# A change to a kernel

A Trainium2 kernel in raw Bass. Each change is traced through the code before it is run; then its result is given, and at the end why.

## The inputs

From the reference program:

~~~python
D_MODEL = 1024
BATCH = 1
SEQ = 1024
DEPTH = 1
DEC_BATCH = 1
DEC_SEQ = 32
PAST_LEN = 256
CHUNK = 64
Q_BLOCK = 128
SB_HEADS = 8
SB_HEAD_DIM = 64
SB_WIDTH = SB_HEADS * SB_HEAD_DIM
MLA_HEADS = 8
MLA_NOPE_DIM = 64
MLA_ROPE_DIM = 32
MLA_V_DIM = 64
MLA_Q_LORA = 384
MLA_KV_LORA = 256
MLA_WIDTH = MLA_HEADS * MLA_V_DIM
ROPE_THETA = 10000.0
PEER_HEADS = 8
PEER_N_KEYS = 128
PEER_N_EXPERTS = PEER_N_KEYS * PEER_N_KEYS
PEER_TOPK = 16
PEER_KEY_DIM = 256
PEER_HALF = PEER_KEY_DIM // 2
PEER_BLOCK = 128
ALPHA = (2.0 * DEPTH) ** 0.25
BETA = (8.0 * DEPTH) ** -0.25
EPS = 1e-5
NEG_INF = -1e30
IN_SIZES = (SB_WIDTH, SB_WIDTH, SB_WIDTH, MLA_Q_LORA, MLA_KV_LORA, MLA_ROPE_DIM, D_MODEL, D_MODEL)
IN_SPLITS = tuple(int(s) for s in np.cumsum(IN_SIZES)[:-1])
IN_WIDTH = int(sum(IN_SIZES))
kernel_name = "hybrid_stickbreak_mla_peer_stream_step"
~~~

The reference program's inputs, by name, type and shape:

~~~text
x_prompt: float32 [1, 1024, 1024]
x_sample: float32 [1, 32, 1024]
cache_sb_k: float32 [1, 1, 256, 8, 64]
cache_sb_v: float32 [1, 1, 256, 8, 64]
cache_mla_ckv: float32 [1, 1, 256, 256]
cache_mla_kpe: float32 [1, 1, 256, 32]
w_in: float32 [1, 1024, 4256]
q_norm_g: float32 [1, 384]
w_uq: float32 [1, 384, 768]
kv_norm_g: float32 [1, 256]
w_uk: float32 [1, 256, 512]
w_uv: float32 [1, 256, 512]
w_oa: float32 [1, 512, 1024]
w_ob: float32 [1, 512, 1024]
w_out: float32 [1, 1024, 1024]
ln1_g: float32 [1, 1024]
ln1_b: float32 [1, 1024]
peer_wq: float32 [1, 1024, 2048]
peer_sub_keys: float32 [1, 8, 2, 128, 128]
peer_u: float32 [1, 16384, 1024]
peer_v: float32 [1, 16384, 1024]
ln2_g: float32 [1, 1024]
ln2_b: float32 [1, 1024]
~~~

## The kernel

This version passes the check below. Parts that the changes do not touch are left out, as marked.

~~~python
from contextlib import ExitStack
import concourse.bass as bass
from concourse import mybir
F32 = mybir.dt.float32
BF16 = mybir.dt.bfloat16
U32 = mybir.dt.uint32
ALU = mybir.AluOpType
ACT = mybir.ActivationFunctionType
AX = mybir.AxisListType.X
P = 128
D = 1024
KC = D // P
# ... lines 13 to 16 left out
HEADS, HD = 8, 64
SBW = HEADS * HD
QL, KVL, RD = 384, 256, 32
QC, VC = QL // P, KVL // P
MD = HD + RD
CHUNK = 64
PKEYS, TOPK, EXPERTS = 128, 16, 128 * 128
# ... lines 24 to 34 left out
FG = 108512
# ... lines 36 to 42 left out
    def at(self, name, offset, shape, dtype=F32):
        return self.nc.alloc_sbuf_tensor_at(name, shape, dtype, offset=self.BASE + offset)
class Group:
    def __init__(self, n, tiles):
# ... lines 47 to 49 left out
        self.at, self.width = {}, 0
        for t in tiles:
            self.at[t] = self.width
            self.width += rows_of(t)
        self.old = P * self.prompt[0]
        self.past = self.old + self.width
# ... lines 56 to 62 left out
def sems(nc, stack, *names, ids=None):
    return [stack.enter_context(nc.semaphore(n, num=None if ids is None else next(ids))) for n in names]
def banks(nc, stack, name, n):
    return [stack.enter_context(nc.psum_tensor(f"{name}{i}", [P, 512], F32)) for i in range(n)]
def hybrid_stream_step(nc, a):
# ... lines 68 to 71 left out
    a["peer_scores"] = nc.dram_tensor("peer_scores", ((TILES + 1) * HEADS, P, 2 * PKEYS), F32).ap()
    a["dense_hT"] = nc.dram_tensor("dense_hT", (P, KC, P * DENSE), F32).ap()
# ... lines 74 to 79 left out
    m["far"] = mem.at("far_mask", 2048, [P, P])
    m["eps"] = mem.at("epsilon", 2560, [P, 1])
    m["iota_u"] = mem.at("rank_iota_u", 2624, [P, TOPK], U32)
    m["iota"] = mem.at("rank_iota", 2688, [P, TOPK])
    m["token_u"] = mem.at("dense_token_u", 2752, [P, DENSE], U32)
    m["token"] = mem.at("dense_token", 2784, [P, DENSE])
    m["zero"] = mem.at("zeros", 4064, [P, 1024])
    m["dense_hT_in"] = mem.at("dense_hT", FG + 38912, [P, KC, P * DENSE])
    m["key_columns"] = [mem.at(f"key_columns{i}", FG + 51200 + 4096 * i, [P, KC, P]) for i in range(5)]
# ... lines 89 to 96 stand in the diff
        m["gate_stored"] = sems(nc, s, *[f"gate_stored{i}" for i in range(4)])
        m["h_stored"] = sems(nc, s, "h_stored_a", "h_stored_b")
        m["scores_stored"] = sems(nc, s, *[f"scores_stored{i}" for i in range(SCORE_STAGES)])
        m["keys_in"] = sems(nc, s, *[f"key_columns_in{i}" for i in range(5)])
        bg = Experts(nc, mem, s, a, m)
        spaces = [foreground(mem, g) for g in groups]
        for g in groups:
            f = spaces[g.n]
            project(nc, mem, a, m, f, g, bg, groups[:g.n])
            stick_attend(nc, mem, a, m, f, g, bg, groups[:g.n + 1])
            mla_project(nc, mem, a, m, f, g, bg)
            mla_attend(nc, mem, a, m, f, g, bg)
            merge(nc, mem, a, m, f, g, bg)
# ... lines 110 to 112 left out
def foreground(mem, g):
    n, W, at = g.n, g.width, mem.at
# ... lines 115 to 124 left out
    f["mv"] = at(f"mla_v{n}", FG + 32768, [P, g.key_tiles, SBW])
    f["mqT"] = at(f"mla_qT{n}", FG + 49152, [P, HEADS, W])
    f["obT"] = at(f"mla_outT{n}", FG + 92032, [P, 4, W])
    f["mergedT"] = at(f"mergedT{n}", FG + 24576, [P, KC, W])
    f["w_out"] = at(f"w_out{n}", FG + 36864, [P, KC, D])
    f["ln1_g"] = at(f"ln1_g{n}", FG + 69632, [P, D])
    f["ln1_b"] = at(f"ln1_b{n}", FG + 73728, [P, D])
    f["hT"] = at(f"hT{n}", FG + 86016, [P, KC, W])
    f["xT"] = at(f"xT{n}", FG + 38912, [P, KC, W])
# ... lines 134 to 141 stand in the diff
    NORM_AFTER = 10
    IDS = 192
    SLOTS, FLATS = 22, 8
# ... lines 145 to 154 stand in the diff
        self.nc, self.a, self.m = nc, a, m
        self.ring = mem.at("expert_rows", 4064, [P, self.RING, 2 * D])
        self.h = [mem.at(f"h_tile{i}", 77792 + 4096 * i, [P, D]) for i in range(2)]
        self.acc = [mem.at(f"ff_sum{i}", 85984 + 4096 * i, [P, D]) for i in range(2)]
        self.sc = [mem.at(f"expert_scores{i}", 94176 + 1024 * i, [P, 2, PKEYS]) for i in range(2)]
        at = lambda name, offset, shape, dtype=F32: mem.at(name, 96224 + offset, shape, dtype)
        self.best = at("best", 0, [P, 2, TOPK])
        self.besti = at("best_index", 128, [P, 2, TOPK], U32)
        self.pos = at("pair_position", 384, [P, TOPK], U32)
# ... lines 164 to 168 left out
        self.left = at("scores_left", 1024, [P, 2, PKEYS])
# ... lines 170 to 187 left out
        (self.fine, self.soft, self.shared, self.indexed, self.dotted, self.gelud, self.weighed, self.used, self.sum_set,
         self.step, self.log_done, self.rstd_done, self.bias_done, self.scaled, self.gained, self.y_done) = sems(
            nc, stack, "route_step", "softmax_step", "gates_ready", "index_ready", "dotted", "gelu_done", "coef_done", "place_used", "ff_sum_set",
            "y_step", "y_log", "y_rstd", "y_bias", "y_scaled", "y_gained", "y_done")
        self.got = sems(nc, stack, *[f"place_in{i}" for i in range(self.RING)])
        self.sc_in = sems(nc, stack, "expert_scores_in0", "expert_scores_in1")
        self.h_in = sems(nc, stack, *[f"h_tile_in{i}" for i in range(len(GATHERED))])
        self.y_out = sems(nc, stack, *[f"y_out{i}" for i in range(len(GATHERED))])
        self.added = sems(nc, stack, *[f"gates_added{i}" for i in range(DENSE)])
        self.lay_out()
        self.blocks = 0
        self.table = None
    def lay_out(self):
# ... lines 201 to 216 left out
        for p, (kind, _) in enumerate(self.places):
            total[p % self.RING] += 16 if kind == "row" else 32
# ... lines 219 to 222 left out
        for p, (kind, x) in enumerate(self.places):
            step = x + self.LAG if kind == "row" else self.tile_last[x] + self.LAG + self.NORM_AFTER + 1
# ... lines 225 to 239 left out
        for block, rows, batch, heads, _ in self.SHARES:
# ... lines 241 to 288 left out
    def clear_last(self, pool):
        if self.blocks >= 2:
            pool.sem_clear(self.stage_ids(self.blocks))
    def begin(self, g, stage):
        self.ids = iter(self.stage_ids(self.blocks))
        self.blocks += 1
        self.block = (g, stage)
        self.events = self.beside.get(self.block, [])
        self.at, self.last_part = {"DVE": 0, "ACT": 0}, 0
        self.table = None
    def upto(self, engine, part):
        start, end = self.at[engine], int(len(self.events) * part + 1e-6)
        self.at[engine] = max(start, end)
# ... lines 302 to 309 left out
    def act(self, part):
        for e in self.upto("ACT", self.last_part if part < 1 else 1):
            if e[0] == "rows":
                self.act_rows(self.nc.scalar, range(e[1], e[1] + e[2]))
            elif e[2] == self.SOFTMAX_AFTER:
                self.act_softmax(self.nc.scalar, e[1])
            elif e[2] == self.INDEX_AFTER:
# ... lines 317 to 354 left out
    def fetch(self, pool, p):
        kind, x = self.places[p]
        to = self.ring[:, p % self.RING, :]
        if kind == "gains":
            pool.dma_start(to[:, 0:D], self.a["ln2_g"].partition_broadcast(P)).then_inc(self.got[p % self.RING], 16)
            pool.dma_start(to[:, D:2 * D], self.a["ln2_b"].partition_broadcast(P)).then_inc(self.got[p % self.RING], 16)
# ... lines 361 to 367 left out
        pool.indirect_dma_start(to, None, self.a["experts"], bass.IndirectOffsetOnAxis(ap=index[:, k:k + 1], axis=0)
# ... lines 369 to 390 left out
    def act_softmax(self, act, r):
# ... lines 392 to 394 left out
        elif t != SAMPLE:
# ... lines 396 to 436 left out
    def act_rows(self, act, steps):
# ... lines 438 to 441 left out
        rows = [x for x in steps if x < self.n_rows]
# ... lines 443 to 445 left out
        elif rows:
# ... lines 447 to 540 left out
        before = self.count[r, n] - self.STAGE_OPS[n]
# ... lines 542 to 554 left out
    def stage(self, v, r, n):
# ... lines 556 to 589 left out
        return [v.scalar_tensor_tensor(self.expert[:], self.pick[:, 0, :], float(PKEYS), self.pick[:, 1, :], ALU.mult, ALU.add)]
    def unit_of(self, t, h):
        return self.units.index((GATHERED.index(t), t, h))
def wait_for_scores(engine, m, groups):
    units = HEADS * sum(len(tiles) for tiles in GROUPS[:groups])
    for i in range(SCORE_STAGES):
        if units:
            engine.wait_ge(m["scores_stored"][i], 16 * units // SCORE_STAGES)
def project(nc, mem, a, m, f, g, bg, earlier):
    bg.begin(g.n, "project")
    with ExitStack() as s:
        W = g.width
        xT, w = f["xT"], f["w_in"]
# ... lines 603 to 607 left out
        blocks = [(0, SBW, "q"), (SBW, SBW, "k"), (2 * SBW, SBW, "v"), (c0, QL, "c"),
                  (c0 + QL, KVL + RD, "ckr"), *[(c0 + QL + KVL + RD + 512 * i, 512, "g") for i in range(4)]]
        plan = []
        for b, (_, width, kind) in enumerate(blocks):
            if kind == "v":
                plan += [(b, "v", 0, t) for t in g.tiles]
                continue
            for j in range(width // P):
                plan.append((b, kind[0], P * j, {"c": j + QC * (kind == "ckr")}.get(kind[0], j)))
            if kind == "ckr":
                plan.append((b, "r", KVL, 0))
        N = len(plan)
        on_act = [e[1] != "r" for e in plan]
        freed_by = [sum(1 for k in range(n + 1) if on_act[k] == on_act[n]) for n in range(N)]
        gates_of = [n for n, e in enumerate(plan) if e[1] == "g"]
        acts = lambda b: sum(1 for n in range(last_of[b] + 1) if on_act[n])
        fixed_in, old_in, filled, copied, turned_by, rope_half, kpe_done, made, zeroed = sems(
            nc, s, "fixed_in", "old_keys_in", "p_filled", "p_copied", "p_turned", "p_rope_half", "kpe_done", "const_made", "zeros_set", ids=bg.ids)
        w_in = sems(nc, s, "w_in_a", "w_in_b", ids=bg.ids)
        first_w_in = sems(nc, s, "first_w_in", "rest_of_first_w_in", ids=bg.ids)
        x_in, = sems(nc, s, "x_in", ids=bg.ids)
# ... lines 629 to 634 stand in the diff
            n_old = 0
            wait_for_scores(sp, m, g.n)
            for b, (col, width, kind) in enumerate(blocks):
                if b >= 2:
                    sp.wait_ge(filled, last_of[b - 2] + 1)
                if b == 0 and g.n > 0:
                    continue
                if b == 0:
                    for x in range(width // P):
                        sp.dma_start(w[0][:, :, P * x:P * (x + 1)], w_rows[:, :, P * x:P * (x + 1)]).then_inc(first_w_in[x > 0], 16)
                        if x == 0:
# ... lines 646 to 659 stand in the diff
                        n_old += 2
                    if g.old:
                        sp.dma_start(f["kT"][:, :, 0:g.old], a["out_kT"].rearrange("(k p) t -> p k t", p=P)[:, :, 0:g.old]).then_inc(old_in, 16)
                        sp.dma_start(f["v"][:, 0:g.prompt[0], :], a["out_v"][0:g.old, :].rearrange("(k p) c -> p k c", p=P)).then_inc(old_in, 16)
                        n_old += 2
            sp.wait_ge(copied, acts(1))
            for to, at, n in g.runs:
                sp.dma_start(a["out_kT"].rearrange("(k p) t -> p k t", p=P)[:, :, at:at + n], f["kT"][:, :, g.old + to:g.old + to + n]).then_inc(m["out_stored"], 16)
            sp.wait_ge(copied, acts(2))
# ... lines 669 to 673 left out
            for to, at, n in g.runs:
                sp.dma_start(a["out_kpeT"][:, at:at + n], f["kpeT"][HD:MD, to:to + n]).then_inc(m["out_stored"], 16)
# ... lines 676 to 699 left out
                pool.tensor_copy(m["iota"][:], m["iota_u"][:]).then_inc(made, 1)
                pool.tensor_copy(m["token"][:], m["token_u"][:]).then_inc(made, 1)
                pool.wait_ge(made, 14)
                pool.wait_ge(zeroed, 1)
            bg.pool()
        @block.tensor
        def _(pe):
            seen = 0
            for n, (b, kind, col, j) in enumerate(plan):
# ... lines 709 to 715 stand in the diff
                elif n == 0:
                    pe.wait_ge(first_w_in[0], 16)
                    pe.wait_ge(x_in, 16 * len(g.runs))
                elif n == 1 and g.n == 0:
                    pe.wait_ge(first_w_in[1], 16 * (SBW // P - 1))
                if n >= NB:
                    k = n - NB
                    pe.wait_ge(copied if on_act[k] else turned_by, freed_by[k])
                out = ps[n % NB]
                for k in range(KC):
                    if kind == "v":
                        r = rows_of(j)
                        mm = nc.tensor.matmul(out[0:r, :], xT[:, k, g.at[j]:g.at[j] + r], w[b % 2][:, k, :],
                                              start=(k == 0), stop=(k == KC - 1))
                    elif kind == "r":
                        mm = nc.tensor.matmul(out[HD:HD + 2 * RD, 0:W], w[b % 2][:, k, col:col + 2 * RD], xT[:, k, :],
                                              start=(k == 0), stop=(k == KC - 1))
                    else:
                        mm = nc.tensor.matmul(out[:, 0:W], w[b % 2][:, k, col:col + P], xT[:, k, :],
                                              start=(k == 0), stop=(k == KC - 1))
                mm.then_inc(filled, 1)
        @block.vector
        def _(dve):
            for n, (b, kind, col, j) in enumerate(plan):
                if kind == "r":
                    dve.wait_ge(fixed_in, 32 * len(g.runs))
                    dve.wait_ge(filled, n + 1)
                    nc.vector.tensor_tensor(turned[HD:MD, :], ps[n % NB][HD:MD, 0:W], f["cos"][HD:MD, :], ALU.mult).then_inc(rope_half, 1)
                    nc.vector.tensor_tensor(f["kpeT"][HD:MD, :], ps[n % NB][MD:MD + RD, 0:W], f["sin"][HD:MD, :], ALU.mult).then_inc(turned_by, 1)
                    dve.wait_ge(rope_half, 1)
                    dve.wait_ge(turned_by, 1)
                    nc.vector.tensor_tensor(f["kpeT"][HD:MD, :], f["kpeT"][HD:MD, :], turned[HD:MD, :], ALU.add).then_inc(kpe_done, 1)
                bg.dve((n + 1) / N)
# ... lines 749 to 755 stand in the diff
                act.wait_ge(filled, e + 1)
                src = ps[e % NB]
                if kind == "q":
                    nc.scalar.mul(f["qT"][:, j, :], src[:, 0:W], float(HD) ** -0.5).then_inc(copied, 1)
                elif kind == "k":
                    nc.scalar.copy(f["kT"][:, j, g.old:g.old + W], src[:, 0:W]).then_inc(copied, 1)
                elif kind == "v":
                    r = rows_of(j)
                    nc.scalar.copy(f["v"][0:r, g.slot(j), :], src[0:r, :]).then_inc(copied, 1)
                elif kind == "c":
                    nc.scalar.copy(f["craw"][:, j, :], src[:, 0:W]).then_inc(copied, 1)
                else:
# ... lines 768 to 772 left out
                    for to, at, wide in g.runs:
                        act.dma_start(a["gatesT"][row:row + P, at:at + wide], gate[n % 4][:, to:to + wide]).then_inc(gate_out[n % 4], 16)
# ... lines 775 to 782 left out
def stick_attend(nc, mem, a, m, f, g, bg, upto):
    bg.begin(g.n, "stick")
    with ExitStack() as s:
# ... lines 786 to 800 left out
        Z = 6
        zb = banks(nc, s, f"log_weight_ps{g.n}_", Z)
        ob = banks(nc, s, f"stick_out_ps{g.n}_", 2)
        z_done, abs_done, exp_done, ln_done, sp_done, sp_masked, rest_done, zeroed, s_done, w_done, av_done, o_copied = sems(
            nc, s, "z_done", "abs_done", "exp_neg_abs_done", "ln_done", "sp_done", "sp_masked", "rest_done", "rest_zeroed",
            "log_weight_done", "weight_done", "av_done", "stick_o_copied", ids=bg.ids)
# ... lines 807 to 809 left out
        def scores(u):
            for x in range(4):
                for n in (2 * u, 2 * u + 1):
                    i, nq, key, rows, vt, diag, par, last = items[n]
                    at, half = g.at[i], slice(HD * par, HD * par + HD)
                    mm = nc.tensor.matmul(zb[n % Z][0:rows, nq * x:nq * (x + 1)], f["kT"][half, x, key:key + rows],
                                          f["qT"][half, x, at:at + nq], start=(x == 0), stop=(x == 3), skip_group_check=True)
                    if x == 3:
                        mm.then_inc(z_done, 1)
# ... lines 819 to 833 left out
        def values(u):
            for x in range(4):
                for n in (2 * u, 2 * u + 1):
                    i, nq, key, rows, vt, diag, par, last = items[n]
                    h, half = 2 * x + par, slice(HD * par, HD * par + HD)
                    mm = nc.tensor.matmul(ob[par][half, nq * x:nq * (x + 1)], f["v"][0:rows, vt, HD * h:HD * (h + 1)],
                                          w[n % A][0:rows, nq * x:nq * (x + 1)], start=(diag and x == 0), stop=last,
                                          skip_group_check=True)
                    if x == 3:
                        mm.then_inc(av_done, 1)
# ... lines 844 to 853 left out
        def _(pe):
            for u in range(N // 2 + 3):
# ... lines 856 to 864 left out
                if u < N // 2:
                    if u >= 3:
                        pe.wait_ge(w_done, 2 * u - 4)
                    scores(u)
# ... lines 869 to 921 left out
                        nc.vector.tensor_tensor(v3, v3, m["before"][0:rows, 0:nq].unsqueeze(1).broadcast_to([rows, 4, nq]), ALU.mult).then_inc(sp_masked, 1)
# ... lines 923 to 935 left out
def mla_project(nc, mem, a, m, f, g, bg):
    bg.begin(g.n, "mla_project")
    with ExitStack() as s:
        W, i0 = g.width, 2 * g.n
        lat = f["craw"]
        w_uq = mem.at(f"w_uq{g.n}", FG + 61440, [P, QC, HEADS * MD])
        w_uqs = mem.at(f"w_uq_swapped{g.n}", FG + 70656, [P, QC, HEADS * RD])
# ... lines 943 to 953 left out
        w_in, g_in, old_in, sq_done, ss_done, root_done, inv_done, normed, filled, copied, roped, turned, kpe_in, out_done = sems(
            nc, s, "uw_in", "gain_in", "old_mla_in", "sq_done", "ss_done", "log_done", "inv_done", "normed",
            "m_filled", "m_copied", "m_roped", "m_turned", "m_kpe", "m_out", ids=bg.ids)
        chunks = (range(QC), range(QC, QC + VC))
        squares = [(k, nn) for k in range(2) for nn in chunks[k]]
        plan = []
        for h in range(HEADS):
            if h % 4 == 0:
                plan.append(("s", h // 4, 0, W))
            plan.append(("q", h, 0, W))
        plan += [("k", x, 0, W) for x in range(HEADS // 2)]
        if g.sample:
            plan += [("p", x, 0, PAST) for x in range(HEADS // 2)]
        plan += [("v", t, g.at[t], rows_of(t)) for t in g.tiles]
        if g.sample:
            plan += [("w", x, P * x, P) for x in range(2)]
        N = len(plan)
        kinds = "".join(e[0] for e in plan)
# ... lines 972 to 978 left out
        def _(sp):
            sp.dma_start(gain[:], a["norm_gains"]).then_inc(g_in, 16)
            sp.dma_start(w_uq[:], a["w_uq"].rearrange("(k p) c -> p k c", p=P)).then_inc(w_in, 16)
            sp.dma_start(w_uqs[:], a["w_uq_swapped"].rearrange("(k p) c -> p k c", p=P)).then_inc(w_in, 16)
            sp.dma_start(w_uk[:], a["w_uk"].rearrange("(k p) c -> p k c", p=P)).then_inc(w_in, 16)
            sp.dma_start(w_uv[:], a["w_uv"].rearrange("(k p) c -> p k c", p=P)).then_inc(w_in, 16)
# ... lines 985 to 987 left out
            if g.sample:
                sp.dma_start(past[:], a["past_ckvT"].rearrange("(k p) t -> p k t", p=P)).then_inc(w_in, 16)
# ... lines 990 to 996 left out
            for to, at, n in g.runs:
                sp.dma_start(a["out_ckvT"].rearrange("(k p) t -> p k t", p=P)[:, :, at:at + n], lat[:, QC:QC + VC, to:to + n]).then_inc(out_done, 16)
# ... lines 999 to 1012 left out
        def _(pe):
# ... lines 1014 to 1017 left out
            pe.wait_ge(w_in, 64 + 16 * g.sample)
            pe.wait_ge(normed, len(squares))
            for n, (kind, j, at, width) in enumerate(plan):
                if n >= NB:
                    k = n - NB
                    if kinds[k] == "s":
                        pe.wait_ge(turned, 8 * (plan[k][1] + 1))
# ... lines 1025 to 1029 left out
                if kind in "qs":
                    for k in range(QC):
                        if kind == "q":
                            mm = nc.tensor.matmul(out[0:MD, 0:W], w_uq[:, k, MD * j:MD * (j + 1)], lat[:, k, :],
                                                  start=(k == 0), stop=(k == QC - 1))
                        else:
                            mm = nc.tensor.matmul(out[:, 0:W], w_uqs[:, k, P * j:P * (j + 1)], lat[:, k, :],
                                                  start=(k == 0), stop=(k == QC - 1))
                else:
                    for k in range(VC):
                        latent = past[:, k, at:at + width] if kind in "pw" else lat[:, QC + k, at:at + width]
                        if kind in "kp":
                            mm = nc.tensor.matmul(out[:, 0:width], w_uk[:, k, P * j:P * (j + 1)], latent,
                                                  start=(k == 0), stop=(k == VC - 1))
                        else:
                            mm = nc.tensor.matmul(out[0:width, :], latent, w_uv[:, k, :], start=(k == 0), stop=(k == VC - 1))
                mm.then_inc(filled, 1)
        @block.scalar
        def _(act):
# ... lines 1049 to 1059 left out
            for n, (kind, j, at, width) in enumerate(plan):
                if kind != "s":
                    act.wait_ge(filled, n + 1)
                    if kind == "q":
                        nc.scalar.copy(f["mqT"][0:HD, j, :], ps[n % NB][0:HD, 0:W]).then_inc(copied, 1)
                    elif kind in "kp":
                        key = g.old if kind == "k" else g.past
                        for x in range(2):
                            nc.scalar.copy(f["mkT"][0:HD, 2 * j + x, key:key + width], ps[n % NB][HD * x:HD * (x + 1), 0:width]).then_inc(copied, 1)
                    else:
                        slot = g.slot(j) if kind == "v" else g.key_tiles - 2 + j
                        nc.scalar.copy(f["mv"][0:width, slot, :], ps[n % NB][0:width, :]).then_inc(copied, 1)
                bg.act((n + 1) / N)
        @block.vector
        def _(dve):
# ... lines 1075 to 1080 left out
            for n, (kind, h, at, width) in enumerate(plan):
                if kind == "q":
                    dve.wait_ge(filled, n + 1)
                    if h:
                        dve.wait_ge(roped, h)
                    src, swp, quarter = ps[n % NB], ps[turns[h // 4] % NB], slice(RD * (h % 4), RD * (h % 4 + 1))
# ... lines 1087 to 1091 left out
def mla_attend(nc, mem, a, m, f, g, bg):
    bg.begin(g.n, "mla")
    with ExitStack() as s:
# ... lines 1095 to 1109 left out
        sp = [s.enter_context(nc.psum_tensor(f"score_ps{i0 + i}", [P, 1024], F32)) for i in range(2)]
        tp = s.enter_context(nc.psum_tensor(f"probsT_ps{g.n}", [P, 1024], F32))
        op = s.enter_context(nc.psum_tensor(f"mla_out_ps{g.n}", [P, 512], F32))
        oT = s.enter_context(nc.psum_tensor(f"mla_outT_ps{g.n}", [P, 512], F32))
        s_done, masked, max_done, nm_done, p_done, t_done, t_copied, av_done, inv_done, on_done, oT_done, oT_copied = sems(
            nc, s, "ms_done", "ms_masked", "max_done", "nm_done", "p_done", "t_done", "t_copied", "m_av_done",
            "m_inv", "on_done", "oT_done", "oT_copied", ids=bg.ids)
# ... lines 1117 to 1119 left out
        def _(sp):
# ... lines 1121 to 1123 left out
            for to, at, n in g.runs:
                sp.dma_start(f["gates"][0][:, :, to:to + n], a["gatesT"].rearrange("(g k p) t -> k p g t", g=2, p=P)[0][:, :, at:at + n]).then_inc(m["sig0_in"], 16)
# ... lines 1126 to 1134 left out
        def _(pe):
            for t in range(N + 3):
                if t < N:
# ... lines 1138 to 1142 left out
                    for c in range(0, nk, 512):
                        w = min(512, nk - c)
                        mm = nc.tensor.matmul(sp[t % 2][0:r, c:c + w], f["mqT"][0:MD, h, g.at[i]:g.at[i] + r],
                                              f["mkT"][0:MD, h, first + c:first + c + w], start=True, stop=True)
                    mm.then_inc(s_done, 1)
                n = t - 1
                if 0 <= n < N:
# ... lines 1150 to 1154 left out
                    for x, (off, rows, vt) in enumerate(keys_of(i)[2]):
                        mm = nc.tensor.transpose(tp[0:rows, P * x:P * x + r], p[n % 2][0:r, off:off + rows], m["ident"][0:r, 0:r])
                    mm.then_inc(t_done, 1)
                n = t - 2
                if 0 <= n < N:
# ... lines 1160 to 1165 left out
                    for x, (off, rows, vt) in enumerate(tiles):
                        mm = nc.tensor.matmul(op[0:r, HD * h:HD * (h + 1)], pT[n % 2][0:rows, P * x:P * x + r],
                                              f["mv"][0:rows, vt, HD * h:HD * (h + 1)], start=(x == 0), stop=(x == len(tiles) - 1),
                                              skip_group_check=True)
                    mm.then_inc(av_done, 1)
                n = t - 3
                if 0 <= n < N and items[n][1] == HEADS - 1:
# ... lines 1173 to 1177 left out
                    for x in range(4):
                        mm = nc.tensor.transpose(oT[:, P * x:P * x + r], on[turn(i) % 2][0:r, P * x:P * (x + 1)], m["ident"][0:r, 0:r])
                    mm.then_inc(oT_done, 1)
# ... lines 1181 to 1246 left out
def merge(nc, mem, a, m, f, g, bg):
    bg.begin(g.n, "merge")
    with ExitStack() as s:
        W = g.width
        WB = 5
# ... lines 1252 to 1255 left out
        next_in, filled, opened, gated, merged = sems(nc, s, "next_weights_in", "g_filled", "g_sigmoid", "g_gated", "g_merged", ids=bg.ids)
        sig_in = sems(nc, s, "sig_in_a", "sig_in_b", ids=bg.ids)
        wo_in = sems(nc, s, *[f"wo_in{i}" for i in range(WB)], ids=bg.ids)
        block = s.enter_context(nc.Block(no_gpsimd_drain=True))
        @block.sync
        def _(sp):
            def load_w_o(j):
                if j >= WB:
                    sp.wait_ge(filled, j - WB + 1)
# ... lines 1265 to 1267 left out
            for j in range(1, KC):
# ... lines 1269 to 1275 left out
                for to, at, n in g.runs:
                    sp.dma_start(sig[j % 2][:, :, to:to + n], a["gatesT"].rearrange("(g k p) t -> k p g t", g=2, p=P)[j][:, :, at:at + n]).then_inc(sig_in[j % 2], 16)
# ... lines 1278 to 1287 left out
        def _(pe):
            for j in range(KC):
# ... lines 1290 to 1295 left out
                for x, o in enumerate((f["oaT"], f["obT"])):
                    for k in range(4):
                        mm = nc.tensor.matmul(ps[2 * (j % 4) + x][:, 0:W], wo[j % WB][:, x, k, :], o[:, k, :], start=(k == 0), stop=(k == 3))
                mm.then_inc(filled, 1)
        @block.scalar
        def _(act):
            for j in range(KC):
                if j >= 3 and j % 2:
                    bg.act((j - 1) / KC)
                if j == 0:
                    act.wait_ge(m["sig0_in"], 16 * (runs_before + len(g.runs)))
# ... lines 1307 to 1312 left out
        def _(dve):
            for j in range(KC):
                dve.wait_ge(opened, j + 1)
                dve.wait_ge(filled, j + 1)
                if j >= 2:
                    dve.wait_ge(merged, j - 1)
                for x in range(2):
                    nc.vector.tensor_tensor(part[2 * (j % 2) + x][:], ps[2 * (j % 4) + x][:, 0:W], sig[j % 2][:, x, :],
                                            ALU.mult).then_inc(gated, 1)
                dve.wait_ge(gated, 2 * (j + 1))
                nc.vector.tensor_tensor(f["mergedT"][:, j, :], part[2 * (j % 2)][:], part[2 * (j % 2) + 1][:], ALU.add).then_inc(merged, 1)
                if j % 2:
# ... lines 1325 to 1330 stand in the diff
        w_out, gain, b = f["w_out"], f["ln1_g"], f["ln1_b"]
        i0 = 2 * g.n
        x = [mem.at(f"x_rows{i0 + i}", FG + 4096 * i, [P, D]) for i in range(2)]
        r_ = [mem.at(f"residual{i0 + i}", FG + 8192 + 4096 * i, [P, D]) for i in range(2)]
        hs = [mem.at(f"h_stage{i0 + i}", FG + 16384 + 4096 * i, [P, D]) for i in range(2)]
        st = [mem.at(f"stats{i0 + i}", FG + 99328 + 64 * i, [P, 16]) for i in range(2)]
        ps = banks(nc, s, f"out_ps{g.n}_", 4)
        tp = banks(nc, s, f"hT_ps{g.n}_", 4)
        filled, res_done, step, log_done, rstd_done, scaled, h_done, turned, t_copied = sems(
            nc, s, "n_filled", "n_res", "n_step", "n_log", "n_rstd", "n_scaled", "h_done", "h_turned", "hT_copied", ids=bg.ids)
        x_in = sems(nc, s, "xr_in_a", "xr_in_b", ids=bg.ids)
        h_out = m["h_stored"]
        T = len(g.tiles)
        dense = [t for t in g.tiles if t in DENSE_TILES]
        block = s.enter_context(nc.Block(no_gpsimd_drain=True))
        @block.sync
        def _(sp):
            for n, t in enumerate(g.tiles):
                r = rows_of(t)
                if n >= 2:
# ... lines 1351 to 1358 stand in the diff
                sp.dma_start(a["h_rows"][P * t:P * t + r, :], hs[n % 2][0:r, :]).then_inc(h_out[n % 2], 16)
                if t in dense:
                    d = P * DENSE_TILES.index(t)
                    sp.wait_ge(t_copied, 2 * (n + 1))
                    sp.dma_start(a["dense_hT"][:, :, d:d + P], f["hT"][:, :, g.at[t]:g.at[t] + P]).then_inc(m["hT_stored"], 16)
        @block.gpsimd
        def _(pool):
            bg.clear_last(pool)
            bg.pool()
        @block.tensor
        def _(pe):
            for n in range(T + 1):
                if n < T:
# ... lines 1372 to 1374 left out
                    for c in range(2):
                        for k in range(KC):
                            mm = nc.tensor.matmul(ps[2 * (n % 2) + c][0:r, :], f["mergedT"][:, k, at:at + r],
                                                  w_out[:, k, 512 * c:512 * (c + 1)], start=(k == 0), stop=(k == KC - 1))
                        mm.then_inc(filled, 1)
                n -= 1
                if n >= 0:
# ... lines 1382 to 1385 left out
                    for k in range(KC):
                        mm = nc.tensor.transpose(tp[2 * (n % 2) + k // 4][:, P * (k % 4):P * (k % 4) + r],
                                                 hs[n % 2][0:r, P * k:P * (k + 1)], m["ident"][0:r, 0:r])
                        if k % 4 == 3:
                            mm.then_inc(turned, 1)
        @block.scalar
        def _(act):
            for n in range(T + 1):
                if n < T:
# ... lines 1395 to 1401 left out
                if k >= 0:
                    t = g.tiles[k]
                    r, at = rows_of(t), g.at[t]
                    for y in range(2):
                        act.wait_ge(turned, 2 * k + y + 1)
                        src = tp[2 * (k % 2) + y][:].rearrange("p (x q) -> p x q", x=4)[:, :, 0:r]
                        nc.scalar.copy(f["hT"][:, 4 * y:4 * y + 4, at:at + r], src).then_inc(t_copied, 1)
                bg.act(min(1.0, (n + 1) / T))
        @block.vector
        def _(dve):
            for n, t in enumerate(g.tiles):
# ... lines 1413 to 1415 left out
                dve.wait_ge(x_in[n % 2], 16 * (n // 2 + 1))
                s_ = st[n % 2]
                for c in range(2):
                    cols = slice(512 * c, 512 * (c + 1))
                    dve.wait_ge(filled, 2 * n + c + 1)
# ... lines 1421 to 1427 left out
                bg.dve((n + 0.4) / T)
# ... lines 1429 to 1434 left out
                if n >= 2:
                    dve.wait_ge(turned, 2 * (n - 1))
                    dve.wait_ge(h_out[n % 2], 16 * (h_stores(g.n, n % 2) + n // 2))
                nc.vector.tensor_tensor(hs[n % 2][0:r, :], r_[n % 2][0:r, :], b[0:r, :], ALU.add).then_inc(h_done, 1)
                bg.dve((n + 1) / T)
def score_experts(nc, mem, a, m, f, g, bg, following):
    bg.begin(g.n, "scores")
    with ExitStack() as s:
        W, T = g.width, len(g.tiles)
        i0 = 2 * g.n
        wide = P * T
        wq, sub = f["wq"], f["sub"]
        qT = [mem.at(f"peer_qT{i0 + i}", FG + 18432 + 3072 * i, [P, 2, wide]) for i in range(2)]
        SB = SCORE_STAGES
        stage = [mem.at(f"score_stage{SB * g.n + i}", FG + 24576 + 1024 * i, [P, 2 * PKEYS]) for i in range(SB)]
# ... lines 1450 to 1456 stand in the diff
        block = s.enter_context(nc.Block(no_gpsimd_drain=True))
# ... lines 1458 to 1475 stand in the diff
                sp.dma_start(f2["w_in"][0][:], a["w_in"].rearrange("(k p) c -> p k c", p=P)[:, :, 0:SBW]).then_inc(m["w0_in"], 16)
            if not following:
# ... lines 1478 to 1485 stand in the diff
            bg.clear_last(pool)
            bg.pool()
        @block.tensor
# ... lines 1489 to 1514 stand in the diff
            for i in range(2):
                act.wait_ge(m["h_stored"][i], 16 * h_stores(g.n + 1, i))
            for h in range(HEADS + 1):
                if h < HEADS:
                    for c in range(2):
                        act.wait_ge(q_filled, 2 * h + c + 1)
                        if h >= 2:
                            act.wait_ge(scored, T * (h - 1))
                        src = qp[2 * (h % 2) + c]
# ... lines 1524 to 1528 left out
                if h >= 1:
                    for x in range(T):
                        n = T * (h - 1) + x
                        act.wait_ge(scored, n + 1)
                        if n >= SB:
                            act.wait_ge(sc_out[n % SB], 16 * (stored + n // SB))
                        nc.scalar.copy(stage[n % SB][:], scp[n % 4][:, 0:2 * PKEYS]).then_inc(kept, 1)
# ... lines 1536 to 1542 left out
def dense_experts(nc, mem, a, m, bg):
    bg.begin(len(GROUPS), "dense")
    with ExitStack() as s:
        W = P * DENSE
        LAG, AHEAD = 24, 2
        KB, VB, GB, AB = 5, 5, 4, LAG + 5
# ... lines 1549 to 1557 left out
        (filled, gelud, gated, v_filled, summed, res, step, log_done, rstd_done, bias_done, scaled, gained, y_done, y_out) = sems(
            nc, s, "dense_filled", "dense_gelu", "dense_weighed", "dense_out_filled", "sample_summed", "l_res", "l_step", "l_log",
            "l_rstd", "l_bias", "l_scaled", "l_gained", "l_done", "l_out", ids=bg.ids)
        vals_in = sems(nc, s, *[f"dense_values_in{i}" for i in range(VB)], ids=bg.ids)
        gts_in = sems(nc, s, *[f"dense_gates_in{i}" for i in range(GB)], ids=bg.ids)
        hd_in, s_in, ln_in = sems(nc, s, "dense_h_in", "sample_sums_in", "ln2_in", ids=bg.ids)
# ... lines 1564 to 1567 left out
        def _(sp):
            table = a["experts"].rearrange("(n p) c -> n p c", p=P)
            gates_of = a["gates_by_expert"].rearrange("(n p t) o -> n p (t o)", p=P, t=W)
            for it in range(ET + LAG):
                if 2 <= it < ET:
                    if it >= KB:
                        sp.wait_ge(filled, it - KB + 1)
# ... lines 1575 to 1587 left out
                if it == ET:
                    sp.wait_ge(filled, ET)
# ... lines 1590 to 1609 left out
        def _(pe):
            pe.wait_ge(m["hTd_in"], 16)
            for it in range(ET + LAG):
                if it < ET:
# ... lines 1614 to 1616 left out
                    for k in range(KC):
                        mm = nc.tensor.matmul(up[it % 2][:, 0:W], keys[it % KB][:, k, :], hTd[:, k, :], start=(k == 0), stop=(k == KC - 1))
                    mm.then_inc(filled, 1)
                e = it - LAG
                if e >= 0:
                    pe.wait_ge(gated, e + 1)
                    pe.wait_ge(vals_in[e % VB], 16 * (e // VB + 1))
                    for d in range(DENSE):
                        for half in range(2):
                            mm = nc.tensor.matmul(out[d][:, 512 * half:512 * (half + 1)], w[e % AB][:, P * d:P * (d + 1)],
                                                  vals[e % VB][:, 512 * half:512 * (half + 1)], start=(e == 0), stop=(e == ET - 1))
                    mm.then_inc(v_filled, 1)
# ... lines 1629 to 1640 left out
        def _(act):
            wait_for_scores(act, m, len(GROUPS))
            for it in range(ET + LAG):
                if it < ET:
                    act.wait_ge(filled, it + 1)
# ... lines 1646 to 1702 left out
def kernel(x_prompt, x_sample, cache_sb_k, cache_sb_v, cache_mla_ckv, cache_mla_kpe, w_in, q_norm_g, w_uq, kv_norm_g,
           w_uk, w_uv, w_oa, w_ob, w_out, ln1_g, ln1_b, peer_wq, peer_sub_keys, peer_u, peer_v, ln2_g, ln2_b):
# ... lines 1705 to 1707 left out
    half = RD // 2
    swap = np.concatenate([np.arange(half, RD), np.arange(half)])
    x = np.concatenate([np.asarray(x_prompt)[0], np.asarray(x_sample)[0]], axis=0)
    w_in0, w_uq0 = np.asarray(w_in)[0], np.asarray(w_uq)[0]
    c_kr = 3 * SBW + QL + KVL
    positions = np.concatenate([np.arange(SEQ), PAST + np.arange(NEW)]).astype(np.float32)
    rates = (np.float32(10000.0) ** (-np.arange(half, dtype=np.float32) / np.float32(half))).astype(np.float32)
    angles = rates[:, None] * positions[None, :]
    cos, sin = np.cos(angles), np.sin(angles)
    arrays = {
        "x": x,
        "xT": x.T,
        "w_in": w_in0,
        "w_kr_swapped": w_in0[:, c_kr:c_kr + RD][:, swap],
        "past_sb_kT": np.asarray(cache_sb_k)[0, 0].reshape(PAST, SBW).T,
        "past_sb_v": np.asarray(cache_sb_v)[0, 0].reshape(PAST, SBW),
        "past_ckvT": np.asarray(cache_mla_ckv)[0, 0].T,
        "past_kpeT": np.asarray(cache_mla_kpe)[0, 0].T,
        "cosT": np.concatenate([cos, cos], axis=0),
        "sinT": np.concatenate([-sin, sin], axis=0),
        "norm_gains": np.concatenate([np.asarray(q_norm_g)[0], np.asarray(kv_norm_g)[0]]).reshape(QC + VC, P).T,
        "w_uq": w_uq0,
        "w_uq_swapped": w_uq0.reshape(QL, HEADS, MD)[:, :, HD:][:, :, swap].reshape(QL, HEADS * RD),
# ... lines 1731 to 1737 left out
        "peer_wq": np.asarray(peer_wq)[0],
        "sub_keysT": np.asarray(peer_sub_keys)[0].transpose(0, 1, 3, 2).reshape(HEADS * 2 * PKEYS, PKEYS),
        "experts": np.concatenate([np.asarray(peer_u)[0], np.asarray(peer_v)[0]], axis=1),
        "key_columns": np.asarray(peer_u)[0].reshape(EXPERTS // P, P, KC, P).transpose(0, 3, 2, 1),
# ... lines 1742 to 1746 left out
    a = {k: nc.dram_tensor(f"in_{k}", v.shape, F32, kind="ExternalInput").ap() for k, v in arrays.items()}
# ... lines 1748 to 1750 left out
    outs = {"out_y": (TOKENS, D), "out_kT": (SBW, TOKENS), "out_v": (TOKENS, SBW), "out_ckvT": (KVL, TOKENS), "out_kpeT": (RD, TOKENS)}
    for k, shape in outs.items():
        a[k] = nc.dram_tensor(k, shape, F32, kind="ExternalOutput").ap()
# ... lines 1754 to 1756 left out
    k, ckv, kpe = (np.ascontiguousarray(r[n].T) for n in ("out_kT", "out_ckvT", "out_kpeT"))
# ... lines 1758 to 1760 left out
    new = [[state(k, w, HEADS, HD), state(v, w, HEADS, HD), state(ckv, w, KVL), state(kpe, w, RD)] for w in both]
    return (y[both[0]].reshape(1, SEQ, D), y[both[1]].reshape(1, NEW, D), *new[0], *new[1])
~~~

## The check

Each version is built for the chip and then run in the instruction-level simulator with its race detector on. The run must end, and the outputs must be finite and agree with the reference within bounds. A version can fail by a data race, a semaphore race, a deadlock, NaN or inf, wrong values, a read of memory that it has not written, or a refusal by the build. The simulator fills memory that was never written with NaN and refuses most reads of bytes that still belong to an earlier tile.

## Change 1, to the kernel above

~~~diff
--- before.py
+++ after.py
@@ -89,8 +89,9 @@
     groups = [Group(n, tiles) for n, tiles in enumerate(GROUPS)]
     with ExitStack() as s:
         m["zero_done"], = sems(nc, s, "dense_gates_zeroed")
-        m["x_in"], m["w0_in"], m["sig0_in"], m["wq0_in"] = sems(
-            nc, s, "next_xT_in", "next_w_in_in", "next_gates_in", "next_wq_in")
+        m["x_in"], m["w0_in"], m["sig0_in"], m["sub0_in"] = sems(
+            nc, s, "next_xT_in", "next_w_in_in", "next_gates_in", "next_sub_keys_in")
+        m["wq_in"] = sems(nc, s, "next_wq_in_a", "next_wq_in_b")
         m["wo0_in"] = sems(nc, s, "next_w_o_in_a", "next_w_o_in_b")
         m["hTd_in"], = sems(nc, s, "dense_hT_in")
         m["out_stored"], m["mla_stored"], m["hT_stored"] = sems(nc, s, "keys_and_values_stored", "mla_stored", "dense_hT_stored")
@@ -134,8 +135,10 @@
     f["w_in"] = [at(f"w_in_block{2 * n + i}", FG + 51200 + 16384 * i, [P, KC, 512]) for i in range(2)]
     f["w_o"] = [at(f"w_o{5 * n + i}", FG + x, [P, 2, 4, P]) for i, x in enumerate((99712, 104416 - FG, 0, 4096, 12288))]
     f["gates"] = [at(f"gates{2 * n + i}", FG + x, [P, 2, W]) for i, x in enumerate((82432, 8192))]
-    f["wq"] = [at(f"wq_head{3 * n + i}", FG + x, [P, KC, 2 * PKEYS]) for i, x in enumerate((77824, 0, 8192))]
-    f["sub"] = [at(f"sub_keysT{3 * n + i}", FG + x, [P, 2, PKEYS]) for i, x in enumerate((98304, 16384, 17408))]
+    halves = ((77824, 81920), (99712, 104416 - FG), (0, 4096), (8192, 12288))
+    f["wq"] = [[at(f"wq_half{8 * n + 2 * i + c}", FG + x, [P, KC // 2, 2 * PKEYS]) for c, x in enumerate(xs)] for i, xs in enumerate(halves)]
+    f["sub"] = [at(f"sub_keysT{HEADS * n + h}", FG + (30720 + 1024 * h if h else 98304), [P, 2, PKEYS]) for h in range(HEADS)]
+    f["subs"] = at(f"sub_keysT_all{n}", FG + 31744, [P, HEADS - 1, 2, PKEYS])
     return f
 class Experts:
     RING, LAG = 9, 4
@@ -145,10 +148,10 @@
     STAGE_OPS = (2, 4, 2, 3, 1, 2, 1, 1, 2, 1, 1, 1, 1)
     SOFTMAX_AFTER, INDEX_AFTER = 6, 12
     SHARES = (
-        ((1, "project"), 46, 1, 7, 10), ((1, "stick"), 18, 4, 5, 36), ((1, "mla_project"), 9, 1, 1, 14), ((1, "mla"), 12, 2, 4, 30),
-        ((1, "merge"), 11, 2, 1, 14), ((1, "norm"), 9, 1, 1, 12), ((1, "scores"), 24, 1, 5, 12),
-        ((2, "project"), 46, 1, 5, 26), ((2, "stick"), 26, 4, 5, 64), ((2, "mla_project"), 10, 1, 2, 30), ((2, "mla"), 22, 2, 4, 56),
-        ((2, "merge"), 11, 2, 2, 24), ((2, "norm"), 11, 1, 1, 20), ((2, "scores"), 23, 1, 5, 20),
+        ((1, "project"), 42, 1, 9, 10), ((1, "stick"), 18, 2, 5, 38), ((1, "mla_project"), 10, 1, 1, 16), ((1, "mla"), 16, 2, 4, 34),
+        ((1, "merge"), 7, 1, 1, 12), ((1, "norm"), 10, 1, 1, 14), ((1, "scores"), 26, 1, 3, 12),
+        ((2, "project"), 40, 1, 8, 40), ((2, "stick"), 26, 2, 5, 66), ((2, "mla_project"), 12, 1, 2, 30), ((2, "mla"), 25, 2, 4, 60),
+        ((2, "merge"), 7, 1, 1, 18), ((2, "norm"), 12, 1, 1, 22), ((2, "scores"), 27, 1, 3, 28),
         ((3, "dense"), 1000, 1, 24, 108),
     )
     def __init__(self, nc, mem, stack, a, m):
@@ -629,6 +632,13 @@
         gate_out, gates_before = m["gate_stored"], 16 * 4 * sum(len(x.runs) for x in earlier)
         last_of = {b: max(n for n, e in enumerate(plan) if e[0] == b) for b in range(len(blocks))}
         block = s.enter_context(nc.Block(no_gpsimd_drain=True))
+        def load(engine, b, half):
+            col, width, kind = blocks[b]
+            to = w[b % 2][:, 4 * half:4 * half + 4, :]
+            engine.dma_start(to[:, :, 0:width], a["w_in"].rearrange("(k p) c -> p k c", p=P)[:, 4 * half:4 * half + 4, col:col + width]).then_inc(w_in[b % 2], 16)
+            if kind == "ckr":
+                engine.dma_start(to[:, :, width:width + RD],
+                                 a["w_kr_swapped"].rearrange("(k p) c -> p k c", p=P)[:, 4 * half:4 * half + 4, :]).then_inc(w_in[b % 2], 16)
         @block.sync
         def _(sp):
             w_rows = a["w_in"].rearrange("(k p) c -> p k c", p=P)
@@ -646,14 +656,12 @@
                             for to, at, n in g.runs:
                                 sp.dma_start(xT[:, :, to:to + n], a["xT"].rearrange("(k p) t -> p k t", p=P)[:, :, at:at + n]).then_inc(x_in, 16)
                     continue
-                sp.dma_start(w[b % 2][:, :, 0:width], w_rows[:, :, col:col + width]).then_inc(w_in[b % 2], 16)
-                if kind == "ckr":
-                    sp.dma_start(w[b % 2][:, :, width:width + RD],
-                                 a["w_kr_swapped"].rearrange("(k p) c -> p k c", p=P)).then_inc(w_in[b % 2], 16)
+                load(sp, b, 0)
                 if b == 2:
                     for to, at, n in g.runs:
                         sp.dma_start(f["cos"][HD:MD, to:to + n], a["cosT"][:, at:at + n]).then_inc(fixed_in, 16)
                         sp.dma_start(f["sin"][HD:MD, to:to + n], a["sinT"][:, at:at + n]).then_inc(fixed_in, 16)
+                if b == 6:
                     if g.sample:
                         sp.dma_start(f["kT"][:, :, g.past:g.keys], a["past_sb_kT"].rearrange("(k p) t -> p k t", p=P)).then_inc(old_in, 16)
                         sp.dma_start(f["v"][:, g.key_tiles - 2:g.key_tiles, :], a["past_sb_v"].rearrange("(k p) c -> p k c", p=P)).then_inc(old_in, 16)
@@ -709,7 +717,7 @@
                 if b != seen:
                     seen = b
                     loads = sum(2 if k == "ckr" else 1 for x, (_, _, k) in enumerate(blocks) if 1 <= x <= b and x % 2 == b % 2)
-                    pe.wait_ge(w_in[b % 2], 16 * loads)
+                    pe.wait_ge(w_in[b % 2], 32 * loads)
                 if n == 0 and g.n > 0:
                     pe.wait_ge(m["w0_in"], 16 * g.n)
                     pe.wait_ge(m["x_in"], 16 * g.n)
@@ -749,7 +757,11 @@
         @block.scalar
         def _(act):
             n = done = 0
+            load(act, 1, 1)
             for e, (b, kind, col, j) in enumerate(plan):
+                if e and b != plan[e - 1][0] and b + 1 < len(blocks):
+                    act.wait_ge(filled, e)
+                    load(act, b + 1, 1)
                 if kind == "r":
                     bg.act((e + 1) / N)
                     continue
@@ -1325,6 +1337,10 @@
                     bg.dve((j + 1) / KC)
 def h_stores(groups, i):
     return sum((len(tiles) + 1 - i) // 2 for tiles in GROUPS[:groups])
+def load_queries(engine, a, halves, h, arrived):
+    rows = a["peer_wq"].rearrange("(k p) (h c) -> h p k c", p=P, h=HEADS)[h]
+    for c in range(2):
+        engine.dma_start(halves[c][:], rows[:, 4 * c:4 * c + 4, :]).then_inc(arrived, 16)
 def first_norm(nc, mem, a, m, f, g, bg):
     bg.begin(g.n, "norm")
     with ExitStack() as s:
@@ -1351,8 +1367,9 @@
                     sp.wait_ge(res_done, 2 * (n - 1))
                 sp.dma_start(x[n % 2][0:r, :], a["x"][P * t:P * t + r, :]).then_inc(x_in[n % 2], 16)
                 if n == 1:
-                    sp.dma_start(f["wq"][0][:], a["peer_wq"].rearrange("(k p) (h c) -> h p k c", p=P, h=HEADS)[0]).then_inc(m["wq0_in"], 16)
-                    sp.dma_start(f["sub"][0][:], a["sub_keysT"].rearrange("(h c p) n -> h p c n", h=HEADS, c=2)[0]).then_inc(m["wq0_in"], 16)
+                    for h in range(2):
+                        load_queries(sp, a, f["wq"][h], h, m["wq_in"][h])
+                    sp.dma_start(f["sub"][0][:], a["sub_keysT"].rearrange("(h c p) n -> h p c n", h=HEADS, c=2)[0]).then_inc(m["sub0_in"], 16)
             for n, t in enumerate(g.tiles):
                 r = rows_of(t)
                 sp.wait_ge(h_done, n + 1)
@@ -1450,7 +1467,8 @@
         qp = banks(nc, s, f"peer_q_ps{g.n}_", 4)
         scp = banks(nc, s, f"peer_score_ps{g.n}_", 4)
         q_filled, q_copied, scored, kept = sems(nc, s, "q_filled", "q_copied", "scored", "scores_kept", ids=bg.ids)
-        wq_in = sems(nc, s, "wq_in_a", "wq_in_b", "wq_in_c", ids=bg.ids)
+        wq_in = sems(nc, s, "wq_in_a", "wq_in_b", "wq_in_c", "wq_in_d", ids=bg.ids)
+        sub_in, = sems(nc, s, "sub_keys_in", ids=bg.ids)
         sc_out, stored = m["scores_stored"], HEADS * sum(len(tiles) for tiles in GROUPS[:g.n]) // SB
         per = 3 if g.sample else 2
         copies = 2 + 2 * g.sample
@@ -1458,18 +1476,11 @@
         units = HEADS * T
         @block.sync
         def _(sp):
-            wq_of = a["peer_wq"].rearrange("(k p) (h c) -> h p k c", p=P, h=HEADS)
-            sub_of = a["sub_keysT"].rearrange("(h c p) n -> h p c n", h=HEADS, c=2)
-            def load(h):
-                if h >= 3:
-                    sp.wait_ge(q_filled, 2 * (h - 2))
-                    sp.wait_ge(scored, T * (h - 2))
-                sp.dma_start(wq[h % 3][:], wq_of[h]).then_inc(wq_in[h % 3], 16)
-                sp.dma_start(sub[h % 3][:], sub_of[h]).then_inc(wq_in[h % 3], 16)
             for i in range(2):
                 sp.wait_ge(m["h_stored"][i], 16 * h_stores(g.n + 1, i))
-            load(1)
-            load(2)
+            load_queries(sp, a, wq[2], 2, wq_in[2])
+            sp.dma_start(f["subs"][:], a["sub_keysT"].rearrange("(h c p) n -> p h c n", h=HEADS, c=2)[:, 1:HEADS]).then_inc(sub_in, 16)
+            load_queries(sp, a, wq[3], 3, wq_in[3])
             for g2, f2 in following:
                 for to, at, n in g2.runs:
                     sp.dma_start(f2["xT"][:, :, to:to + n], a["xT"].rearrange("(k p) t -> p k t", p=P)[:, :, at:at + n]).then_inc(m["x_in"], 16)
@@ -1478,8 +1489,9 @@
                 sp.dma_start(m["dense_hT_in"][:], a["dense_hT"]).then_inc(m["hTd_in"], 16)
                 for e in range(2):
                     sp.dma_start(m["key_columns"][e][:], a["key_columns"][e]).then_inc(m["keys_in"][e], 16)
-            for h in range(3, HEADS):
-                load(h)
+            for h in range(4, HEADS):
+                sp.wait_ge(q_filled, 2 * (h - 3))
+                load_queries(sp, a, wq[h % 4], h, wq_in[h % 4])
             sp.wait_ge(m["hT_stored"], 16 * sum(t in DENSE_TILES for tiles in GROUPS[:g.n + 1] for t in tiles))
         @block.gpsimd
         def _(pool):
@@ -1489,26 +1501,30 @@
         def _(pe):
             for h in range(HEADS + 1):
                 if h < HEADS:
-                    if h == 0:
-                        pe.wait_ge(m["wq0_in"], 32 * (g.n + 1))
+                    if h < 2:
+                        pe.wait_ge(m["wq_in"][h], 32 * (g.n + 1))
                     else:
-                        pe.wait_ge(wq_in[h % 3], 32 * (h // 3 + (h % 3 > 0)))
+                        pe.wait_ge(wq_in[h % 4], 32 * (h // 4 + (h % 4 >= 2)))
                     for c in range(2):
                         if h >= 2:
                             pe.wait_ge(q_copied, copies * (h - 2) + copies * (c + 1) // 2)
                         for k in range(KC):
-                            mm = nc.tensor.matmul(qp[2 * (h % 2) + c][:, 0:W], wq[h % 3][:, k, PKEYS * c:PKEYS * (c + 1)], f["hT"][:, k, :],
+                            mm = nc.tensor.matmul(qp[2 * (h % 2) + c][:, 0:W], wq[h % 4][k // 4][:, k % 4, PKEYS * c:PKEYS * (c + 1)], f["hT"][:, k, :],
                                                   start=(k == 0), stop=(k == KC - 1))
                         mm.then_inc(q_filled, 1)
                 if h >= 1:
                     pe.wait_ge(q_copied, copies * h)
+                    if h == 1:
+                        pe.wait_ge(m["sub0_in"], 16 * (g.n + 1))
+                    elif h == 2:
+                        pe.wait_ge(sub_in, 16)
                     for x, t in enumerate(g.tiles):
                         n = T * (h - 1) + x
                         if n >= 4:
                             pe.wait_ge(kept, n - 3)
                         for c in range(2):
                             mm = nc.tensor.matmul(scp[n % 4][:, PKEYS * c:PKEYS * (c + 1)], qT[(h - 1) % 2][:, c, P * x:P * (x + 1)],
-                                                  sub[(h - 1) % 3][:, c, :], start=True, stop=True)
+                                                  sub[h - 1][:, c, :], start=True, stop=True)
                         mm.then_inc(scored, 1)
         @block.scalar
         def _(act):
~~~

### Trace

1. The hunks in order.
- Global semaphores: `wq0_in` becomes `sub0_in`, plus `m["wq_in"]` (two).
- `foreground`: `wq` becomes four slots of two half tensors `[P, 4, 256]` (4096 bytes each). `sub` becomes eight tensors, and `subs` lies over seven of them.
- `SHARES`: new row, batch, head and fifth numbers.
- `project`: `load(engine, b, half)`. SP loads half 0 and the scalar queue half 1; the old-key loads move from b = 2 to b = 6; the PE waits `32 * loads`.
- `load_queries` is added. `first_norm` preloads heads 0 and 1 and `sub[0]`.
- `score_experts`: `wq_in` has four semaphores, `sub_in` is added, the load loop starts at head 4, and the PE waits and operands follow.

2. Does `w_in` count right? Blocks: 0 q, 1 k, 2 v, 3 c, 4 ckr, 5 to 8 g. Each `load` adds 16, and ckr adds 32, on each of two queues.
- b=1: SP 16 + scalar 16 = 32, wait 32·1.
- b=3: total 64, wait 32·2. b=2: 32, wait 32.
- b=4: 32 + 64 = 96; `loads` = 1 + 2 = 3, wait 96.
- b=6: 128, wait 128. b=8: 160, wait 160.

Every wait needs all issued increments. Could block b+2's increments stand in for a late one? SP issues b+2 after `sp.wait_ge(filled, last_of[b - 2] + 1)`, which lies behind the PE's own wait for block b. The scalar side is tested in step 3. The Trainium skill's DMA page warns that two DMAs in flight on one semaphore can fill each other's partial counts; here the wait is for the sum of both, so that case does not arise.

3. Scalar loads. `load(act, 1, 1)` opens. Then, at the first plan entry e of block b, `act.wait_ge(filled, e)` and `load(act, b + 1, 1)`. At b=1, e = last_of[0]+1, so block 0's matmuls have completed before w[0] is overwritten by block 2. At b=4, e is the first ckr entry; block 3 has been read, and block 5 goes to w[1]. At b=7 block 8 is loaded, and at b=8 `b + 1 < len(blocks)` stops it. Could the transition fall on the "r" entry, skipped by `continue`? The test stands before the `continue`, and "r" follows two "c" entries of its block anyway. All blocks 1 to 8 get half 1 once.

4. Can this deadlock? PE at block b+1 needs the scalar engine at the first entry of b, which needs `filled` e, already produced without block b+1. The background is the other coupling: DVE stops at "r" until `filled` n+1. That matmul needs block 4's half, issued at the first entry of block 3. By then the scalar background has asked only for shares before entry n, which DVE's `bg.dve` covered before it stopped. No cycle in the printed lines.

5. Where does `load(act, 1, 1)` write for g.n > 0? w[1] is FG+67584..83968 and crosses the previous `wq[0]` at FG+77824..86016. Heads 0 and 4 have been read by then: the previous block's PE work ends with `scored`, and SP's DMAs go out no earlier in the same way. The ordering is the boundary between Blocks, on which SP's own load of block 1 (half 0, same tensor) rests too; that is the builder's Block, not printed. Operand shapes: `to[:, :, 0:width]` is [P, 4, width] on both sides, and ckr's 288+32 = 320 fits 512.

6. Old keys at b=6. At b=6 itself SP has no wait other than `filled` for block 4. Destinations are `kT[:, :, 0:g.old]`, `v` old slots and past slots, disjoint from the copies to `g.old:g.old + W`. `n_old` is still 2 per branch. The DRAM source was stored by earlier groups; going later only loosens this. The final wait on `old_in` is left out, but `n_old` reaches it unchanged. `fixed_in` stays at b=2, and the DVE count 32·runs holds.

7. Memory of the new query halves (relative to FG).
- Slot 0: 77824..86016, ending where `hT` starts.
- Slot 1: 99712..103808 and absolute 104416..108512, just below FG. These are the bytes of `w_o` 0 and 1.
- Slot 2: 0..8192; slot 3: 8192..16384.
- `sub[0]`: 98304..99328; `stats` 99328..99456.

Slot 1 is loaded in `first_norm`. Does anything there live in it? `w_o` is read only by the PE in `merge`, a Block before. Norm tensors are `x_rows` 0..8192, `residual` ..16384, `h_stage` ..24576, `mergedT` 24576..36864, `w_out` 36864..69632, gains ..77824, `hT` 86016..98304, `stats`. No overlap with slots 0 or 1. Slots 2 and 3 lie on `x_rows` and `residual`, and are loaded only in the scores Block.

8. `subs`: 31744 + 7·1024 = 38912, the start of `xT`, so the next group's `xT` load stays clear. `sub[h]` at 30720+1024h matches `subs[:, h-1]`: h=1 31744, h=7 37888..38912. Who writes `sub[1..7]` under that name? Nobody; the bytes come through `subs`. Both are fixed-address SBUF tensors and the bytes are really written, in the same [c, n] order; the race order is by `sub_in`. Whether an owner check by name objects is not shown. Does `score_stage` reach 31744? It starts at 24576 with 1024 each, so up to seven stages fit. `SCORE_STAGES` is in left-out lines; with 24 units per group, 4 or 6 would fit and 8 would not. No verdict from an unseen constant.

9. PE waits in scores. h=0,1: `m["wq_in"][h]` at 32(g.n+1); norm adds 2·16 per head per group. h=2: 32·(0+1)=32; h=3: 32; h=4: 32·(1+0)=32, first use of `wq_in[0]`; h=5: 32; h=6: 32·2=64; h=7: 64. All match. SP reload of h=4 waits `q_filled` 2, i.e. head 0's two chunks read; h=7 waits 8, head 3 done. Head h+4's load cannot satisfy head h's wait, since it follows `q_filled` of h.

10. The dropped `scored` wait protected `sub` slots; they are no longer reused, so nothing remains for it to guard. `sub[0]`: PE waits `sub0_in` at 16(g.n+1) at h=1. `sub[1]` onwards: `sub_in` 16 at h=2, before the first read `sub[h - 1]`. Half indexing `wq[h % 4][k // 4][:, k % 4, ...]` against rows 4c..4c+3: k=5 gives half 1, row 1, correct.

11. `SHARES`. Rows: group 1 129 before; after 42+18+10+16+7+10+26 = 129. Group 2: 149 before; 40+26+12+25+7+12+27 = 149 after. Heads: 9+5+1+4+1+1+3 = 24 and 8+5+2+4+1+1+3 = 24, both as before. Could rows outrun their routed heads? After the first stage 42 rows need 3 heads and 9 are routed; cumulative heads never trail. Could live slots overflow? Routed lead at a group's end is unchanged (24 heads against 129 rows, 48 against 278), and inside it stays below that end value. How the fifth number is used and slots are assigned is left out.

12. Semaphores: three new global against one removed, scores Block 7 to 9, below `project`'s 14 and dense's 26 from the same id pool. No leftover use of `wq0_in` in the printed lines.

13. Weighing: no fault found in counts, WAR orders or layout. The riskiest access is the PE's read of `sub[h - 1]` through a second name, closed by `pe.wait_ge(sub_in, 16)`; next is the scalar queue's overwrite of `w[b % 2]`, closed by `act.wait_ge(filled, e)`. What remains open is `SCORE_STAGES` and the hidden lay-out. The forecast is a pass.

Verdict before the run: it passes the check (chance of passing: 79 in 100).

### Result

The version read memory that it had not written, or went out of bounds.

~~~text
RuntimeError: Attempt to read data for sbuf tensor sub_keysT1_194 (id: 151) accessed memory that's potentially conflicting with
  - sub_keysT_all0_201 (line 44, 
~~~

## Trying a fix

The message refuses a read of `sub_keysT1_194` because its memory may conflict with `sub_keysT_all0_201`; the text is cut after line 44. Change 1 places group 0's `sub[1]` at FG + 30720 + 1024 = FG + 31744, exactly where `subs` begins. Only the DMA into `f["subs"]` fills these bytes. At h = 2 the PE waits for `sub_in`, then reads `sub[h - 1]`, which is `sub[1]`, a tensor never written under that name. The wait orders the bytes but does not change their owner. Step 8 left this point open. The new `f["sub"]` list with its second name set it off. A repair must read heads 1 to 7 through `subs` and keep the single bulk load. Query halves are loaded and read under one name, so they need no such mending.

~~~diff
--- before.py
+++ after.py
@@ -138,5 +138,5 @@
     halves = ((77824, 81920), (99712, 104416 - FG), (0, 4096), (8192, 12288))
     f["wq"] = [[at(f"wq_half{8 * n + 2 * i + c}", FG + x, [P, KC // 2, 2 * PKEYS]) for c, x in enumerate(xs)] for i, xs in enumerate(halves)]
-    f["sub"] = [at(f"sub_keysT{HEADS * n + h}", FG + (30720 + 1024 * h if h else 98304), [P, 2, PKEYS]) for h in range(HEADS)]
+    f["sub"] = [at(f"sub_keysT{n}", FG + 98304, [P, 2, PKEYS])]
     f["subs"] = at(f"sub_keysT_all{n}", FG + 31744, [P, HEADS - 1, 2, PKEYS])
     return f
@@ -1524,6 +1524,7 @@
                             pe.wait_ge(kept, n - 3)
                         for c in range(2):
+                            keys = sub[0][:, c, :] if h == 1 else f["subs"][:, h - 2, c, :]
                             mm = nc.tensor.matmul(scp[n % 4][:, PKEYS * c:PKEYS * (c + 1)], qT[(h - 1) % 2][:, c, P * x:P * (x + 1)],
-                                                  sub[h - 1][:, c, :], start=True, stop=True)
+                                                  keys, start=True, stop=True)
                         mm.then_inc(scored, 1)
         @block.scalar
~~~

Head 0 is still read from `sub[0]`; for h = 2 to 8 the index `h - 2` runs from 0 to 6 and reads the tensor that the bulk DMA wrote, after `sub_in`. Addresses, byte order and counts stay as they were. No space is added. The first run stopped in group 0's scoring, so a fault in later groups, the score stages or the expert layout could still be hidden. The traced counts make a pass the likelier result. Chance of passing: 84 in 100.

The patched version passed the check.

The run confirms that reading heads 1 to 7 through `subs` meets the check; the patched version was not run on a chip. The patch adds no order and moves no data: each operand names the same addresses as before, so the program does the same and only the check's ownership rule is satisfied. It gives up the seven aliased tensors, but keeps the bulk load. The try's "must" was too strong: by the check's rule, seven separate loads, each written into the tensor that is later read, would also give the bytes their right owner (not run). No other printed place needs mending.

## Why change 1 failed

The rule comes from the check's text: most reads of bytes that still belong to an earlier tile are refused, so the bytes of this matmul operand must be read under the name that wrote them. Before the change each key slot was loaded and read as the same tensor, `sub[h % 3]`.

A chip would likely read correct keys (not run): layouts agree, and the full 16 on `sub_in` means, by the Trainium skill's DMA page, that all data landed.

The trace in hindsight. Step 8 went wrong. It found that nobody writes `sub[1..7]` under that name, then set this aside with "Whether an owner check by name objects is not shown". The check does say so: the simulator "refuses most reads of bytes that still belong to an earlier tile". That the physical bytes were written and ordered by `sub_in` was taken as enough. Step 13 repeated it, closing the aliased read with `pe.wait_ge(sub_in, 16)`, a wait that settles order but not ownership.

Step 4's "No cycle in the printed lines" holds: the patched version keeps those load and background lines and passes the check, which includes deadlock. Step 11's row and head sums recount correctly (129, 149, 24, 24).

To carry over. When several fixed-address loads are merged into one wide tensor, check that every later read goes through the tensor that the load writes; a semaphore wait orders an aliased read but does not make it legal for this simulator.
